# A change to a kernel

A Trainium2 kernel in Tile for eight cores. Each change is traced through the code before it is run; then its result is given, and at the end why.

## The inputs

From the reference program:

~~~python
D_MODEL = 1024
BATCH = 1
SEQ = 1024
DEPTH = 1
POOL_WINDOWS = (2, 4, 8, 16)
POOL_GROUPS = len(POOL_WINDOWS)
POOL_WIDTH = D_MODEL // 2
POOL_GROUP_DIM = POOL_WIDTH // POOL_GROUPS
HEAD_DIM = 64
N_Q_HEADS = D_MODEL // 128
N_KV_HEADS = 2
Q_PER_KV = N_Q_HEADS // N_KV_HEADS
ATTN_WIDTH = N_Q_HEADS * HEAD_DIM
KV_WIDTH = N_KV_HEADS * HEAD_DIM
WINDOW = 128
BLOCK = WINDOW
ROPE_THETA = 10000.0
N_BRANCHES = 2
IN_COLS = POOL_WIDTH + ATTN_WIDTH + 2 * KV_WIDTH + N_BRANCHES * D_MODEL
SPLITS = (POOL_WIDTH, POOL_WIDTH + ATTN_WIDTH, POOL_WIDTH + ATTN_WIDTH + KV_WIDTH,
          POOL_WIDTH + ATTN_WIDTH + 2 * KV_WIDTH)
N_GROUPS = 4
EXPERTS_PER_GROUP = 8
N_EXPERTS = N_GROUPS * EXPERTS_PER_GROUP
TOP_K = 2
D_EXPERT = D_MODEL // 2
MOE_BLOCK = 128
ALPHA = (2 * DEPTH) ** 0.25
BETA = (8 * DEPTH) ** -0.25
LN_EPS = 1e-5
kernel_name = "hybrid_pool_bandattn_hiermoe_encoder"
_drawn_inputs = setup_float32
def setup_float32(seed: int = 0) -> dict:
    key = jax.random.key(0)
    ks = jax.random.split(key, 24)
    n = jax.random.normal
    f32 = jnp.float32
    C = POOL_GROUP_DIM
    return {
        "x": n(ks[0], (BATCH, SEQ, D_MODEL), f32),
        "w_in": n(ks[1], (DEPTH, D_MODEL, IN_COLS), f32) * D_MODEL ** -0.5,
        "b_in": 0.02 * n(ks[2], (DEPTH, IN_COLS), f32),
        "w_pool_mix": n(ks[3], (DEPTH, POOL_GROUPS, C, C), f32) * C ** -0.5,
        "b_pool_mix": 0.02 * n(ks[4], (DEPTH, POOL_GROUPS, C), f32),
        "pool_scale": 1.0 + 0.1 * n(ks[5], (DEPTH, POOL_WIDTH), f32),
        "attn_sink": 0.5 * n(ks[6], (DEPTH, N_Q_HEADS), f32),
        "w_pool_br": n(ks[7], (DEPTH, POOL_WIDTH, D_MODEL), f32) * POOL_WIDTH ** -0.5,
        "w_attn_br": n(ks[8], (DEPTH, ATTN_WIDTH, D_MODEL), f32) * ATTN_WIDTH ** -0.5,
        "w_o": n(ks[9], (DEPTH, D_MODEL, D_MODEL), f32) * D_MODEL ** -0.5 * BETA,
        "ln1_g": 1.0 + 0.02 * n(ks[10], (DEPTH, D_MODEL), f32),
        "ln1_b": 0.02 * n(ks[11], (DEPTH, D_MODEL), f32),
        "w_router_group": n(ks[12], (DEPTH, D_MODEL, N_GROUPS), f32) * D_MODEL ** -0.5,
        "b_router_group": 0.01 * n(ks[13], (DEPTH, N_GROUPS), f32),
        "w_router_expert": n(ks[14], (DEPTH, D_MODEL, N_EXPERTS), f32) * D_MODEL ** -0.5,
        "b_router_expert": 0.01 * n(ks[15], (DEPTH, N_EXPERTS), f32),
        "w_gate": n(ks[16], (DEPTH, N_EXPERTS, D_MODEL, D_EXPERT), f32) * D_MODEL ** -0.5,
        "w_up": n(ks[17], (DEPTH, N_EXPERTS, D_MODEL, D_EXPERT), f32) * D_MODEL ** -0.5,
        "w_down": n(ks[18], (DEPTH, N_EXPERTS, D_EXPERT, D_MODEL), f32) * D_EXPERT ** -0.5 * BETA,
        "ln2_g": 1.0 + 0.02 * n(ks[19], (DEPTH, D_MODEL), f32),
        "ln2_b": 0.02 * n(ks[20], (DEPTH, D_MODEL), f32),
    }
def setup_float32(seed=0):
    import zlib
    import numpy as np
    out = dict(_drawn_inputs(seed))
    spreads = {}
    factors = {'b_in': 5.678,
     'b_pool_mix': 5.576,
     'attn_sink': 29.696,
     'b_router_group': 28.661,
     'b_router_expert': 23.646,
     'ln2_g': 8.05,
     'ln2_b': 8.368}
    for name, (base, spread) in spreads.items():
        noise = np.random.default_rng([zlib.crc32(name.encode()), seed]).standard_normal(out[name].shape)
        drawn = base * np.exp(spread * noise) if base else spread * noise
        out[name] = __import__('jax').numpy.asarray(drawn.astype(out[name].dtype))
    for name, factor in factors.items():
        out[name] = (out[name] * factor).astype(out[name].dtype)
    return out
def setup_inputs():
    return {k: jnp.asarray(v).astype(jnp.bfloat16) for k, v in setup_float32(0).items()}
~~~

## The kernel

This version passes the check below. Parts that the changes do not touch are left out, as marked.

~~~python
import numpy as np
import ml_dtypes
import concourse.bass as bass
import concourse.tile as tile
from concourse import mybir
from concourse.replica_groups import CoreAddress, get_dma_mask_from_physical, logical_to_physical_core_id
BF = mybir.dt.bfloat16
F32 = mybir.dt.float32
I32 = mybir.dt.int32
U32 = mybir.dt.uint32
ACT = mybir.ActivationFunctionType
ALU = mybir.AluOpType
AX = mybir.AxisListType
ALPHA = 2.0 ** 0.25
EPS = 1e-5
GRP = [list(range(8))]
CAPE = 192
CAPR = 96
NSLOT = 4 * CAPE
NB = NSLOT // 128
NR = 8 * CAPR
ALL3 = ("core_a", "core_b", "hbm")
def input_shard_spec():
    e = (None, ALL3, None, None)
    return {"w_gate": e, "w_up": e, "w_down": e}
def _tables():
    bf = ml_dtypes.bfloat16
    pos = np.arange(-128, 1152, dtype=np.float32)
    inv = (10000.0 ** (-np.arange(0, 64, 2, dtype=np.float32) / 64)).astype(np.float32)
    ang = (pos[:, None] * inv[None, :]).astype(np.float32)
    cs = np.concatenate([np.cos(ang), np.sin(ang)], axis=1).astype(np.float32)
    i = np.arange(128)
    mask = np.zeros((8, 128, 384), np.float32)
    mask[:, :, :128] = np.where(i[None, :] >= i[:, None], 0.0, -1e30)
    mask[:, :, 256:] = np.where(i[None, :] <= i[:, None], 0.0, -1e30)
    mask[0, :, :128] = -1e30
    mask[7, :, 256:] = -1e30
    own = np.zeros((8, 128, 4, 128), np.float32)
    halo = np.zeros((8, 16, 4, 128), np.float32)
    for c in range(8):
        for g, w in enumerate((2, 4, 8, 16)):
            for t in range(128):
                T = 128 * c + t
                lo, hi = max(T - w // 2, 0), min(T - w // 2 + w, 1024)
                for s in range(lo, hi):
                    r = s - 128 * c
                    if r < 0:
                        halo[c, r + 8, g, t] += 1.0 / (hi - lo)
                    elif r >= 128:
                        halo[c, 8 + r - 128, g, t] += 1.0 / (hi - lo)
                    else:
                        own[c, r, g, t] += 1.0 / (hi - lo)
                own[c, t, g, t] -= 1.0
    eb = np.zeros((8, 128, 4), np.float32)
    for c in range(8):
        eb[c] = 4 * c + np.arange(4)
    fx = np.zeros((128, 9 + 12), np.float32)
    fx[:, 0:9] = 4.0 * np.arange(9)
    fx[:, 10::2] = 4096.0
    ident = np.eye(128, dtype=np.float32)
    sel = np.zeros((14, 14, 128), np.float32)
    for r in range(14):
        sel[r, r] = 1.0
    upper = (i[:, None] < i[None, :]).astype(np.float32)
    iota = np.tile(np.arange(256, dtype=np.float32), (128, 1))
    tokc = np.zeros((128, 8, 4, 4), np.float32)
    tokc[:, :, :, 0] = i[:, None, None]
    tokc[:, :, :, 1] = 128.0 * np.arange(8)[None, :, None]
    tokc[:, :, :, 3] = (CAPR * np.arange(8) - 4096.0)[None, :, None]
    cb = np.concatenate([ident, upper, iota, tokc.reshape(128, 128)], axis=1)
    csw = cs.reshape(10, 128, 64)
    pf = np.zeros((8, 128, 196 + 21 + 128), np.float32)
    pb = np.zeros((8, 128, 896 + 512), np.float32)
    for c in range(8):
        pf[c, :, 0:192] = csw[c:c + 3].transpose(1, 0, 2).reshape(128, 192)
        pf[c, :, 192:196] = eb[c]
        pf[c, :, 196:217] = fx
        pf[c, :, 217:345] = ident
        pb[c, :, 0:384] = mask[c]
        pb[c, :, 384:896] = own[c].reshape(128, 512)
        pb[c, 0:16, 896:1408] = halo[c].reshape(16, 512)
    return pf, pb.astype(bf), cb.astype(bf), sel.reshape(14, 1792).astype(bf)
def kernel(tc, ins, outs):
    nc = tc.nc
    pf_np, pb_np, cb_np, sel_np = _tables()
    pf_d = nc.inline_tensor(pf_np, name="pf_tab")
    pb_d = nc.inline_tensor(pb_np, name="pb_tab")
    cb_d = nc.inline_tensor(cb_np, name="cb_tab")
    sel_d = nc.inline_tensor(sel_np, name="sel_tab")
    x = ins["x"]
    w_in = ins["w_in"][0]
    pid = nc.sync.partition_id()
    lpid = bass_max0(nc, pid)
    rpid = bass_min7(nc, pid)
    from contextlib import ExitStack
    with ExitStack() as st:
        pc = st.enter_context(tc.sbuf_pool(name="const", bufs=1))
        pw = st.enter_context(tc.sbuf_pool(name="wts", bufs=1))
        pk = st.enter_context(tc.sbuf_pool(name="work", bufs=1))
        pp = st.enter_context(tc.psum_pool(name="ps", bufs=8))
        dp = st.enter_context(tc.tile_pool(name="dram", bufs=1, space=bass.MemoryType.DRAM))
        def bank(dt=F32):
            n = 512 if dt == F32 else 1024
            return pp.tile([128, n], dt, name="bank")
        x1b = pk.tile([128, 1024], BF, name="x1b")
        xa1 = pk.tile([128, 1024], F32, name="xa1")
        keep = pk
        mix = ExitStack()
        pk = mix.enter_context(tc.sbuf_pool(name="mixer", bufs=1))
# ... lines 110 to 112 left out
        def bulk(out, in_, after=None):
            i = nc.sync.dma_start(out=out, in_=in_)
            if chain:
                tc.add_manual_dep(i.ins, chain[-1].ins.name, mybir.DependencyInfo(mybir.DependencyClass.NoSync, mybir.DependencyReason.DATA), reason="load order")
            if len(chain) >= 4:
                tc.add_manual_dep(i.ins, chain[-4].ins.name, mybir.DependencyInfo(mybir.DependencyClass.Sync, mybir.DependencyReason.DATA), reason="load pacing")
            if after is not None:
                tc.add_manual_dep(i.ins, getattr(after, "ins", after).name, mybir.DependencyInfo(mybir.DependencyClass.Sync, mybir.DependencyReason.DATA), reason="load after")
            chain.append(i)
        xr = pk.tile([128, 3, 1024], BF, name="xr")
        nc.sync.dma_start(out=xr[:, 1], in_=x[0, bass.ds(pid * 128, 128), :])
        nc.sync.dma_start(out=xr[:, 0], in_=x[0, bass.ds(lpid * 128, 128), :])
        nc.sync.dma_start(out=xr[:, 2], in_=x[0, bass.ds(rpid * 128, 128), :])
        cb = pc.tile([128, 640], BF, name="cb")
        nc.scalar.dma_start(out=cb[:], in_=cb_d[:, :])
        ident, upper, iota, tokc = cb[:, 0:128], cb[:, 128:256], cb[:, 256:512], cb[:, 512:640]
        wA = pw.tile([128, 8, 768], BF, name="wA")
        wP = pw.tile([128, 8, 512], BF, name="wP")
        wGp = [pw.tile([128, 16, 512], BF, name=f"wG{i}") for i in range(2)]
        wG = [wGp[0][:, 0:8], wGp[0][:, 8:16], wGp[1][:, 0:8], wGp[1][:, 8:16]]
        kview = lambda a, c0, c1: a[:, c0:c1].rearrange("(k p) f -> p k f", p=128)
        for h in range(2):
            bulk(wA[:, 4 * h:4 * h + 4], kview(w_in[512 * h:512 * h + 512], 512, 1280))
        sel = pc.tile([14, 1792], BF, name="sel")
        nc.scalar.dma_start(out=sel[:], in_=sel_d[:, :])
        rows = pc.tile([14, 512], BF, name="rows")
        nc.vector.memset(rows[:], 0.0)
        nc.scalar.dma_start(out=rows[0:1, :], in_=ins["b_in"][0:1, 512:1024])
        nc.scalar.dma_start(out=rows[1:2, 0:256], in_=ins["b_in"][0:1, 1024:1280])
        nc.scalar.dma_start(out=rows[2:6, :], in_=ins["b_in"][0, 1280:3328].rearrange("(r f) -> r f", f=512))
        for i, n in enumerate(("ln1_g", "ln1_b", "ln2_g", "ln2_b")):
            nc.scalar.dma_start(out=rows[6 + 2 * i:8 + 2 * i, :], in_=ins[n][0].rearrange("(r f) -> r f", f=512))
        pf = pc.tile([128, 345], F32, name="pf")
        nc.sync.dma_start(out=pf[:], in_=pf_d[bass.ds(pid, 1), :, :].rearrange("b p f -> p (b f)"))
        cs = pf[:, 0:192].rearrange("p (b f) -> p b f", b=3)
        eb, fx, idf = pf[:, 192:196], pf[:, 196:217], pf[:, 217:345]
        pbt = pc.tile([128, 1408], BF, name="pbt")
        nc.sync.dma_start(out=pbt[:], in_=pb_d[bass.ds(pid, 1), :, :].rearrange("b p f -> p (b f)"))
        mask, pown, phal = pbt[:, 0:384], pbt[:, 384:896], pbt[0:16, 896:1408]
        sink = pc.tile([128, 8], BF, name="sink")
        nc.scalar.dma_start(out=sink[:], in_=ins["attn_sink"][0:1, :].to_broadcast([128, 8]))
        sinkf = pc.tile([128, 8], F32, name="sinkf")
        nc.vector.tensor_copy(sinkf[:], sink[:])
        bulk(wP[:], kview(w_in, 0, 512))
        bulk(wG[0], kview(w_in, 1280, 1792))
        wmix = pw.tile([128, 4, 128], BF, name="wmix")
        bulk(wmix[:], ins["w_pool_mix"][0].rearrange("g c d -> c g d"))
        bmix = pc.tile([4, 128], BF, name="bmix")
        nc.scalar.dma_start(out=bmix[:], in_=ins["b_pool_mix"][0])
        psc = pc.tile([4, 128], BF, name="psc")
        nc.scalar.dma_start(out=psc[:], in_=ins["pool_scale"][0].rearrange("(g d) -> g d", g=4))
        bulk(wG[1], kview(w_in, 1792, 2304))
        wpb = pw.tile([128, 4, 1024], BF, name="wpb")
        bulk(wpb[:], ins["w_pool_br"][0].rearrange("(k p) f -> p k f", p=128))
        wrb = pc.tile([128, 8, 36], BF, name="wrb")
        bulk(wrb[:, :, 0:4], ins["w_router_group"][0].rearrange("(k p) f -> p k f", p=128))
        bulk(wrb[:, :, 4:36], ins["w_router_expert"][0].rearrange("(k p) f -> p k f", p=128))
        brb = pc.tile([1, 36], BF, name="brb")
        nc.scalar.dma_start(out=brb[:, 0:4], in_=ins["b_router_group"][0:1, :])
        nc.scalar.dma_start(out=brb[:, 4:36], in_=ins["b_router_expert"][0:1, :])
        for i in (2, 3):
            bulk(wG[i], kview(w_in, 1280 + 512 * i, 1792 + 512 * i))
        wab = pw.tile([128, 4, 1024], BF, name="wab")
        bulk(wab[:], ins["w_attn_br"][0].rearrange("(k p) f -> p k f", p=128))
        wo = pw.tile([128, 8, 1024], BF, name="wo")
        for h in range(2):
            bulk(wo[:, 4 * h:4 * h + 4], ins["w_o"][0][512 * h:512 * h + 512].rearrange("(k p) f -> p k f", p=128))
        xd = dp.tile([1024, 1024], BF, name="xd")
        ysd = dp.tile([NR, 1024], BF, name="ysd")
        zt = pc.tile([128, 256], BF, name="zt")
        nc.gpsimd.memset(zt[:], 0.0)
        def after(a, b, sync=False):
            cls = mybir.DependencyClass.Sync if sync else mybir.DependencyClass.NoSync
            tc.add_manual_dep(getattr(a, "ins", a), b.ins.name, mybir.DependencyInfo(cls, mybir.DependencyReason.DATA), reason="order")
        ones1 = pc.tile([1, 128], BF, name="ones1")
        nc.vector.memset(ones1[:], 1.0)
        ones1f = pc.tile([1, 128], F32, name="ones1f")
        nc.vector.memset(ones1f[:], 1.0)
        onesf = pc.tile([128, 128], F32, name="onesf")
        nc.gpsimd.memset(onesf[:], 1.0)
        onesb = pc.tile([128, 128], BF, name="onesb")
        nc.vector.memset(onesb[:], 1.0)
        eg, eu, ed = [], [], []
        def ealloc(e):
            t = pw.tile([128, 16, 512], BF, name=f"egu{e}", tag=("egu0", "egu1", "wG0", "wG1")[e])
            eg.append(t[:, 0:8])
            eu.append(t[:, 8:16])
            ed.append(pw.tile([128, 4, 1024], BF, name=f"ed{e}", tag=("ed0", "ed1", "wP", "wab")[e]))
        ealloc(0)
        ealloc(1)
        def load_gu(e, after=None, part=range(4)):
            for c in part:
                h = c // 2
                kk = slice(4 * h, 4 * h + 4)
                w, n = ((eg, "w_gate"), (eu, "w_up"))[c % 2]
                bulk(w[e][:, kk], ins[n][0, e, 512 * h:512 * h + 512].rearrange("(k p) f -> p k f", p=128), after)
        def load_d(e, after=None):
            for h in range(2):
                bulk(ed[e][:, 2 * h:2 * h + 2], ins["w_down"][0, e, 256 * h:256 * h + 256].rearrange("(k p) f -> p k f", p=128), after)
        load_gu(0)
        load_d(0)
        load_gu(1)
        PEO = tc.manual_schedule(engines={mybir.EngineType.PE})
        PEO.__enter__()
        warm = bank()
        for i in range(30):
            nc.tensor.matmul(warm[:, 0:128], lhsT=onesb[:], rhs=onesb[:], start=True, stop=True)
        xT = {}
        def xtrans(b):
            ps = bank(BF)
            for k in range(8):
                nc.tensor.transpose(ps[:, 128 * k:128 * k + 128], xr[:, b, 128 * k:128 * k + 128], ident)
            t = pk.tile([128, 8, 128], BF, name=f"xT{b}")
            nc.vector.tensor_copy(t[:].rearrange("p k f -> p (k f)"), ps[:])
            xT[b] = t
        for b in (1, 0, 2):
            xtrans(b)
        xTh = pk.tile([128, 8, 16], BF, name="xTh")
        nc.gpsimd.tensor_copy(xTh[:, :, 0:8], xT[0][:, :, 120:128])
        nc.gpsimd.tensor_copy(xTh[:, :, 8:16], xT[2][:, :, 0:8])
        xa = pk.tile([128, 1024], F32, name="xa")
        nc.gpsimd.tensor_scalar(xa[:], xr[:, 1], ALPHA, None, op0=ALU.mult)
        def proj(out, lhs, w, n, boff=None, ks=range(8)):
            for k in ks:
                nc.tensor.matmul(out, lhsT=lhs[:, k], rhs=w[:, k], start=(k == 0), stop=(k == 7 and boff is None))
            if boff is not None and 7 in ks:
                nc.tensor.matmul(out, lhsT=sel[:, 128 * boff:128 * boff + 128], rhs=rows[:, 0:n], start=False, stop=True)
        psq = bank()
        pskv = [bank(), bank(), bank()]
        for ks in (range(0, 4), range(4, 8)):
            for b in range(3):
                proj(pskv[b][:, 0:256], xT[b][:], wA[:, :, 512:768], 256, 1, ks)
            proj(psq[:, 0:512], xT[1][:], wA[:, :, 0:512], 512, 0, ks)
        qr = pk.tile([128, 4, 2, 64], BF, name="qr")
        kr = pk.tile([128, 3, 2, 64], BF, name="kr")
        vv = pk.tile([128, 3, 128], BF, name="vv")
        def rope(src, b, H):
            cosb = cs[:, b, 0:32].unsqueeze(1).to_broadcast([128, 2 * H, 32])
            sinb = cs[:, b, 32:64].unsqueeze(1).to_broadcast([128, 2 * H, 32])
            a = p2.tile([128, H, 2, 32], F32, name=f"ra{H}") if H == 2 else pk.tile([128, H, 2, 32], F32, name=f"ra{H}")
            s = p2.tile([128, H, 2, 32], F32, name=f"rs{H}") if H == 2 else pk.tile([128, H, 2, 32], F32, name=f"rs{H}")
            src2 = src.rearrange("p (h r) -> p h r", r=32)
            nc.vector.tensor_tensor(a[:].rearrange("p h t r -> p (h t) r"), src2, cosb, op=ALU.mult)
            nc.vector.tensor_tensor(s[:].rearrange("p h t r -> p (h t) r"), src2, sinb, op=ALU.mult)
            return a, s
        for b in range(3):
            a, s = rope(pskv[b][:, 0:128], b, 2)
# ... lines 260 to 271 left out
        ub = pk.tile([128, 512], BF, name="ub")
        nc.scalar.copy(ub[:], pu[:])
        ps = bank(BF)
        for b in range(3):
            nc.tensor.transpose(ps[:, 128 * b:128 * b + 128], kr[:, b].rearrange("p v d -> p (v d)"), ident)
        kT = pk.tile([128, 384], BF, name="kT")
        nc.vector.tensor_copy(kT[:], ps[:, 0:384])
        ps = bank(BF)
        for j in range(4):
            nc.tensor.transpose(ps[:, 128 * j:128 * j + 128], qr[:, j].rearrange("p v d -> p (v d)"), ident)
        qT = pk.tile([128, 4, 128], BF, name="qT")
        nc.vector.tensor_copy(qT[:].rearrange("p j t -> p (j t)"), ps[:, 0:512])
        mx = pk.tile([128, 8], F32, name="mx")
        nmx = pk.tile([128, 8], F32, name="nmx")
        lsum = pk.tile([128, 8], F32, name="lsum")
        P = {}
        def score(h):
            v, j = h // 4, h % 4
            ps = bank()
            nc.tensor.matmul(ps[:, 0:384], lhsT=qT[64 * v:64 * v + 64, j], rhs=kT[64 * v:64 * v + 64, :], start=True, stop=True)
            sm = p2.tile([128, 384], F32, name="sm")
            nc.vector.tensor_tensor_reduce(out=sm[:], in0=ps[:, 0:384], in1=mask, scale=0.125, scalar=sinkf[:, h:h + 1],
                                           op0=ALU.add, op1=ALU.max, accum_out=mx[:, h:h + 1])
            nc.gpsimd.tensor_scalar(nmx[:, h:h + 1], mx[:, h:h + 1], -1.0, None, op0=ALU.mult)
            pb = p4.tile([128, 384], BF, name="P")
            nc.scalar.activation(pb[:], sm[:], ACT.Exp, bias=nmx[:, h:h + 1], scale=1.0, accum_out=lsum[:, h:h + 1])
            P[h] = pb
        PTs = {}
        def ptrans(h):
            ps = bank(BF)
            for b in range(3):
                nc.tensor.transpose(ps[:, 128 * b:128 * b + 128], P[h][:, 128 * b:128 * b + 128], ident)
            PT = p2.tile([128, 384], BF, name="PT")
            if h % 2:
                nc.scalar.copy(PT[:], ps[:, 0:384])
            else:
                nc.vector.tensor_copy(PT[:], ps[:, 0:384])
            PTs[h] = PT
        def pv(h):
            v = h // 4
            for b in range(3):
                nc.tensor.matmul(po[:, 64 * h:64 * h + 64], lhsT=PTs[h][:, 128 * b:128 * b + 128], rhs=vv[:, b, 64 * v:64 * v + 64],
                                 start=(b == 0), stop=(b == 2))
        gt = pk.tile([128, 4, 512], BF, name="gt")
        def gate(i):
            ps = bank()
            proj(ps[:], xT[1][:], wG[i], 512, 2 + i)
            nc.scalar.activation(gt[:, i], ps[:], ACT.Tanh, scale=0.5)
        po = bank()
        score(0)
# ... lines 322 to 324 left out
        uh = pk.tile([16, 512], BF, name="uh")
# ... lines 326 to 329 left out
        for g in range(4):
            gs = slice(128 * g, 128 * g + 128)
            nc.tensor.matmul(pq[:, gs], lhsT=ub[:, gs], rhs=pown[:, gs], start=True, stop=False)
            nc.tensor.matmul(pq[:, gs], lhsT=uh[:, gs], rhs=phal[:, gs], start=False, stop=True)
        pT = pk.tile([128, 512], BF, name="pT")
# ... lines 335 to 343 left out
        bsT = pk.tile([128, 80], F32, name="bsT")
# ... lines 345 to 348 left out
        br = pc.tile([1, 36], F32, name="br")
# ... lines 350 to 354 left out
        mT = pk.tile([128, 4, 128], BF, name="mT")
# ... lines 356 to 365 left out
        a0 = pk.tile([128, 1024], BF, name="a0", tag="xT0")
        a1 = pk.tile([128, 1024], BF, name="a1", tag="xT2")
        def branch(lhs, w, dst, gi, h):
            hs = slice(512 * h, 512 * h + 512)
            ps = bank()
            for k in range(4):
                nc.tensor.matmul(ps[:], lhsT=lhs[:, k], rhs=w[:, k, hs], start=(k == 0), stop=(k == 3))
            nc.vector.scalar_tensor_tensor(dst[:, hs], in0=gt[:, gi], scalar=1.0, in1=ps[:], op0=ALU.add, op1=ALU.mult)
# ... lines 374 to 388 left out
        gW = keep.tile([128, 8, 72], F32, name="gW")
# ... lines 390 to 394 left out
        es = pk.tile([128, 8], F32, name="es")
# ... lines 396 to 398 left out
        rl = pk.tile([128, 8], F32, name="rl")
        nc.vector.reciprocal(rl[:], lsum[:])
        ob = pk.tile([128, 8, 64], BF, name="ob")
# ... lines 402 to 406 left out
        rc = pk.tile([128, 72], F32, name="rc")
        nc.scalar.copy(rc[:], pcc[:, 0:72])
        ps = bank(BF)
# ... lines 410 to 412 left out
        oT = pk.tile([128, 4, 128], BF, name="oT")
        nc.vector.tensor_copy(oT[:].rearrange("p k t -> p (k t)"), ps[:, 0:512])
        mgT = pk.tile([128, 8, 128], BF, name="mgT")
        def merge(h):
            ps = bank()
            for k in range(4):
                ks = slice(512 * h + 128 * k, 512 * h + 128 * k + 128)
                nc.tensor.matmul(ps[:, 128 * k:128 * k + 128], lhsT=a0[:, ks], rhs=ident, start=True, stop=False)
                nc.tensor.matmul(ps[:, 128 * k:128 * k + 128], lhsT=a1[:, ks], rhs=ident, start=False, stop=True)
            mv_ = mgT[:, 4 * h:4 * h + 4].rearrange("p k t -> p (k t)")
            nc.vector.tensor_copy(mv_[:, 0:256], ps[:, 0:256])
            nc.scalar.copy(mv_[:, 256:512], ps[:, 256:512])
# ... lines 425 to 427 left out
        merge(1)
        def bcast(row):
            o = []
            for h in range(2):
                ps = bank()
                nc.tensor.matmul(ps[:], lhsT=sel[:, 128 * (6 + 2 * row + h):128 * (7 + 2 * row + h)], rhs=rows[:], start=True, stop=True)
                o.append(ps)
            return o
        def ln_stats(p2, xp, stt):
            mv = p2.tile([128, 2], F32, name="mv")
            nc.vector.bn_aggr(mv[:], stt[:].rearrange("p a b -> p (a b)"))
            ve = p2.tile([128, 1], F32, name="ve")
            nc.gpsimd.tensor_scalar(ve[:], mv[:, 1:2], EPS, None, op0=ALU.add)
            rs = p2.tile([128, 1], F32, name="rs")
            nc.gpsimd.tensor_tensor(rs[:], ve[:], mhalf[:], op=ALU.pow)
            return mv, rs
        mhalf = pc.tile([128, 1], F32, name="mhalf")
        nc.vector.memset(mhalf[:], -0.5)
        xp = pk.tile([128, 1024], F32, name="xp")
        stt = p2.tile([128, 2, 6], F32, name="bst")
        pso = [bank(), bank()]
        pl = bank()
        xpT = pk.tile([128, 8, 128], F32, name="xpT", tag="xr")
        def wo_mm(h, ks):
            hs = slice(512 * h, 512 * h + 512)
            for k in ks:
                nc.tensor.matmul(pso[h][:], lhsT=mgT[:, k], rhs=wo[:, k, hs], start=(k == 0), stop=(k == 7))
            if 7 in ks:
                nc.vector.scalar_tensor_tensor(xp[:, hs], in0=pso[h][:], scalar=0.5, in1=xa[:, hs], op0=ALU.mult, op1=ALU.add)
                nc.vector.bn_stats(stt[:, h], xp[:, hs])
        def rt_T(h):
            ps = bank()
            for k in range(4):
                ks = 512 * h + 128 * k
                nc.tensor.transpose(ps[:, 128 * k:128 * k + 128], xp[:, ks:ks + 128], idf)
            xv = xpT[:, 4 * h:4 * h + 4].rearrange("p k t -> p (k t)")
            nc.scalar.copy(xv[:, 0:256], ps[:, 0:256])
            nc.vector.tensor_copy(xv[:, 256:512], ps[:, 256:512])
        def rt_L(h):
            for k in range(4 * h, 4 * h + 4):
                nc.tensor.matmul(pl[:, 0:36], lhsT=xpT[:, k], rhs=gW[:, k, 0:36], start=(k == 0), stop=(k == 7))
        wo_mm(0, range(8))
        wo_mm(1, range(0, 5))
        with tc.high_priority(offset=40):
# ... lines 472 to 474 left out
        with tc.high_priority(offset=40):
            rt_T(1)
        G = bcast(0)
        Bb = bcast(1)
        rt_L(1)
        mv, rs = ln_stats(p2, xp, stt)
        nrs = p2.tile([128, 1], F32, name="nrs")
        nc.gpsimd.tensor_scalar(nrs[:], rs[:], -1.0, None, op0=ALU.mult)
        lg0 = pk.tile([128, 36], F32, name="lg0")
        lg = keep.tile([128, 36], F32, name="lg")
        with tc.high_priority():
            nc.vector.scalar_tensor_tensor(lg0[:], in0=rc[:, 0:36], scalar=mv[:, 0:1], in1=pl[:, 0:36], op0=ALU.mult, op1=ALU.subtract)
            nc.vector.scalar_tensor_tensor(lg[:], in0=lg0[:], scalar=nrs[:], in1=rc[:, 36:72], op0=ALU.mult, op1=ALU.add)
            gpad = keep.tile([128, 8], F32, name="gpad")
            nc.gpsimd.memset(gpad[:], -3e38)
            nc.vector.tensor_copy(gpad[:, 0:4], lg[:, 0:4])
            gm = keep.tile([128, 8], F32, name="gm")
            nc.vector.max(gm[:], gpad[:])
            gi_ = keep.tile([128, 8], U32, name="gidx")
            nc.vector.max_index(gi_[:], gm[:], gpad[:])
            gif = keep.tile([128, 1], F32, name="gif")
            nc.vector.tensor_copy(gif[:], gi_[:, 0:1])
            pen = keep.tile([128, 4], F32, name="pen")
            nc.vector.tensor_scalar(pen[:], iota[:, 0:4], gif[:], -1e30, op0=ALU.not_equal, op1=ALU.mult)
            el = keep.tile([128, 4, 8], F32, name="el")
            nc.vector.tensor_tensor(el[:], lg[:, 4:36].rearrange("p (g e) -> p g e", g=4), pen[:].unsqueeze(2).to_broadcast([128, 4, 8]), op=ALU.add)
            elf = el[:].rearrange("p g e -> p (g e)")
            tv = keep.tile([128, 8], F32, name="tv")
            nc.vector.max(tv[:], elf)
            ti = keep.tile([128, 8], U32, name="ti")
            nc.vector.max_index(ti[:], tv[:], elf)
            eid = keep.tile([128, 2], F32, name="eid")
            eid_i = nc.vector.tensor_copy(eid[:], ti[:, 0:2])
        tmp = pk.tile([128, 1024], F32, name="lntmp", tag="gt")
# ... lines 509 to 521 left out
        def x_ag(h):
            hs = slice(512 * h, 512 * h + 512)
            with tc.collective(replica_groups=GRP, shared_outs=[xd[:, hs]], sems=1, stream=f"x{h}") as cc:
                (rx,) = cc.sems
                inc = cc.remote_dma_broadcast_einops(xd[:, hs], x1b[:, hs], remote_sem=rx, repeat="R p f -> S (R p) f")
                t = cc.last_trigger
                cc.wait_inc(rx, inc, acquire=[xd[:, hs]])
            return t
        x_ag(0)
        aeid = keep.tile([128, 8, 2], F32, name="aeid")
        with tc.collective(replica_groups=GRP, shared_outs=[aeid[:]], sems=1, stream="i") as cc:
            (ri,) = cc.sems
            inc = cc.remote_dma_broadcast_einops(aeid[:], eid[:], remote_sem=ri, repeat="R p f -> S p R f")
            cc.wait_inc(ri, inc, acquire=[aeid[:]])
        x_trig = x_ag(1)
        PEO.__exit__(None, None, None)
        ealloc(2)
        ealloc(3)
        ysz = ysd[:].rearrange("(p i) f -> p i f", p=128)
        def zfill(i, after=None):
            bulk(ysz[:, 3 * i:3 * i + 3].rearrange("p i (c f) -> p (i c) f", f=256), zt[:].unsqueeze(1).to_broadcast([128, 12, 256]), after)
        load_d(1, x_trig)
        zfill(0)
        mix.close()
        pk = st.enter_context(tc.sbuf_pool(name="moe", bufs=1, reuse_waits="tile"))
        p2 = st.enter_context(tc.sbuf_pool(name="moe2", bufs=2, reuse_waits="tile"))
        PEO = tc.manual_schedule(engines={mybir.EngineType.PE})
        PEO.__enter__()
        ngm = pk.tile([128, 1], F32, name="ngm")
        nc.gpsimd.tensor_scalar(ngm[:], gm[:, 0:1], -1.0, None, op0=ALU.mult)
        gex = pk.tile([128, 4], F32, name="gex")
        gs_ = pk.tile([128, 1], F32, name="gsum")
        nc.scalar.activation(gex[:], lg[:, 0:4], ACT.Exp, bias=ngm[:], scale=1.0, accum_out=gs_[:])
        wk = pk.tile([128, 2], F32, name="wk")
        d1 = pk.tile([128, 1], F32, name="d1")
        nc.gpsimd.tensor_tensor(d1[:], tv[:, 1:2], tv[:, 0:1], op=ALU.subtract)
        ex = pk.tile([128, 1], F32, name="ex")
        nc.scalar.activation(ex[:], d1[:], ACT.Exp)
        den = pk.tile([128, 1], F32, name="den")
# ... lines 561 to 564 left out
        cm = pk.tile([128, 3, 8], BF, name="cm")
        nc.gpsimd.memset(cm[:], 0.0)
        cor = pk.tile([128, 2], F32, name="cor")
        ge = pk.tile([128, 2, 9], F32, name="ge")
# ... lines 569 to 575 left out
        rp = pk.tile([128, 2, 8], F32, name="rp")
        nc.vector.tensor_tensor(rp[:], cm[:, 1:3], pr[:, 0:16].rearrange("p (a b) -> p a b", a=2), op=ALU.mult)
        rk = pk.tile([128, 2], F32, name="rk")
        nc.vector.tensor_reduce(rk[:], rp[:], axis=AX.X, op=ALU.add)
        rov = pk.tile([128, 2], F32, name="rov")
# ... lines 581 to 584 left out
        m0 = pk.tile([128, 8, 4], F32, name="m0")
        m1 = pk.tile([128, 8, 4], F32, name="m1")
        mmp = pk.tile([128, 15, 4], BF, name="mmp")
        nc.gpsimd.memset(mmp[:], 0.0)
        cc01 = pk.tile([128, 3, 8], BF, name="cc01")
        nc.gpsimd.memset(cc01[:], 0.0)
        inf = pk.tile([128, 8, 4, 4], BF, name="infb")
# ... lines 592 to 599 left out
        cf = pk.tile([128, 2, 8], F32, name="cf")
# ... lines 601 to 611 left out
        for t in range(8):
            nc.tensor.matmul(pcnt[:, 0:4], lhsT=onesb[:], rhs=mm[:, t], start=(t == 0), stop=(t == 7))
        posm = pk.tile([128, 8, 4], F32, name="posm")
        posmf = posm[:].rearrange("p t e -> p (t e)")
        nc.vector.tensor_scalar(posmf, mmf, -8192.0, 8192.0, op0=ALU.mult, op1=ALU.add)
        nc.vector.tensor_tensor(posmf, posmf, pp_[:, 0:32], op=ALU.add)
        tp = pk.tile([128, 2, 8], F32, name="tp")
        tpf = tp[:].rearrange("p a b -> p (a b)")
        nc.vector.tensor_scalar(tpf, pt_[:, 0:16], CAPR - 0.5, 4096.0, op0=ALU.is_gt, op1=ALU.mult)
        nc.vector.tensor_tensor(tpf, tpf, pt_[:, 0:16], op=ALU.add)
        nc.vector.tensor_tensor(m0[:], m0[:], tp[:, 0].unsqueeze(2).to_broadcast([128, 8, 4]), op=ALU.mult)
        nc.vector.tensor_tensor(m1[:], m1[:], tp[:, 1].unsqueeze(2).to_broadcast([128, 8, 4]), op=ALU.mult)
        nc.vector.tensor_tensor(inf[:, :, :, 2], m0[:], m1[:], op=ALU.add)
        cnt = pk.tile([128, 4], I32, name="cnt")
        nc.vector.tensor_scalar(cnt[:], pcnt[:, 0:4], float(CAPE), 1.0, op0=ALU.min, op1=ALU.max)
        xTs = pw.tile([128, 8, NSLOT], BF, name="xTs", tag="wA")
        xg4 = pw.tile([128, 4, 1024], BF, name="xg4", tag="wpb")
        yT = pk.tile([128, 8, NSLOT], BF, name="yT")
        pi = bank()
        piv = pi[:, 0:24].rearrange("p (b c) -> p b c", b=6)
        sf = pk.tile([128, 6, 2], F32, name="sf")
        ix = pk.tile([128, 6, 2], I32, name="ix")
        ixc = fx[:, 9:21].rearrange("p (b c) -> p b c", b=6)
        gat = []
        def slots(e):
            oh = []
            for t in range(8):
                o = p2.tile([128, CAPE], BF, name=f"oh{t}")
                nc.vector.tensor_scalar(o[:], iota[:, 0:CAPE], posm[:, t, e:e + 1], None, op0=ALU.is_equal)
                oh.append(o)
            b0 = 3 * (e // 2)
# ... lines 643 to 645 left out
            for b in ((b0,) if e % 2 == 0 else (b0 + 1, b0 + 2)):
                nc.vector.tensor_reduce(sf[:, b], piv[:, b].rearrange("p (o s) -> p o s", s=2), axis=AX.X, op=ALU.add)
                nc.vector.tensor_tensor(ix[:, b], sf[:, b], ixc[:, b], op=ALU.add)
        def gather(b):
            gat.append(nc.gpsimd.indirect_dma_start(out=xg4[:, b % 4], out_offset=None, in_=xd[:],
                                                    in_offset=bass.IndirectOffsetOnAxis(ap=ix[:, b, 0:1], axis=0)))
        def xload(b):
            for h, cp in ((0, nc.vector.tensor_copy), (1, nc.scalar.copy)):
                ps = bank(BF)
                for k in range(4 * h, 4 * h + 4):
                    nc.tensor.transpose(ps[:, 128 * (k % 4):128 * (k % 4) + 128], xg4[:, b % 4, 128 * k:128 * k + 128], ident)
                cp(xTs[:, 4 * h:4 * h + 4, 128 * b:128 * b + 128], ps[:, 0:512].rearrange("p (k t) -> p k t", k=4))
        for e in range(4):
# ... lines 659 to 662 left out
        load_gu(2, gat[2], range(0, 2))
        nreg = [nc.tensor.value_load(cnt[0:1, e:e + 1], min_val=1, max_val=CAPE) for e in range(4)]
        shp = [nc.tensor.shape_register(e) for e in range(4)]
        nc.tensor.move_shape(shp, [[(1, n)] for n in nreg])
        def dyn(ap, e, k):
            return ap if k == 0 else ap.shape_from_register(shp[e])
        hTs = {}
        sc = []
        def gateup(e):
            es_ = slice(CAPE * e, CAPE * e + CAPE)
            hT = p2.tile([128, 4, CAPE], BF, name="hT")
            hTs[e] = hT
            for m in range(4):
                pg, pu_ = bank(), bank()
                for w, dst in ((eg, pg), (eu, pu_)):
                    for k in range(8):
                        nc.tensor.matmul(dyn(dst[:, 0:CAPE], e, k), lhsT=w[e][:, k, 128 * m:128 * m + 128],
                                         rhs=dyn(xTs[:, k, es_], e, k), start=(k == 0), stop=(k == 7))
                th = p2.tile([128, CAPE], F32, name="th")
                nc.scalar.activation(th[:], pg[:, 0:CAPE], ACT.Tanh, scale=0.5)
                nc.vector.scalar_tensor_tensor(th[:], in0=th[:], scalar=1.0, in1=pg[:, 0:CAPE], op0=ALU.add, op1=ALU.mult)
                nc.vector.tensor_tensor(hT[:, m], th[:], pu_[:, 0:CAPE], op=ALU.mult)
        def down(e):
            es_ = slice(CAPE * e, CAPE * e + CAPE)
            for dd in range(4):
                ps = bank()
                pv_ = ps[:].rearrange("p (a n) -> p a n", a=2)
                for a in range(2):
                    d = 2 * dd + a
                    for k in range(4):
                        nc.tensor.matmul(dyn(pv_[:, a, 0:CAPE], e, k), lhsT=ed[e][:, k, 128 * d:128 * d + 128],
                                         rhs=dyn(hTs[e][:, k, :], e, k), start=(k == 0), stop=(k == 3))
                if dd % 2:
                    nc.vector.tensor_copy(yT[:, 2 * dd:2 * dd + 2, es_], pv_[:, :, 0:CAPE])
                else:
                    nc.scalar.copy(yT[:, 2 * dd:2 * dd + 2, es_], pv_[:, :, 0:CAPE])
        def back(b):
            yb = p2.tile([128, 1024], BF, name="yb")[:] if b < 2 else xg4[:, b % 4]
            for h, cp in ((0, nc.vector.tensor_copy), (1, nc.scalar.copy)):
                ps = bank(BF)
                for k in range(4 * h, 4 * h + 4):
                    nc.tensor.transpose(ps[:, 128 * (k % 4):128 * (k % 4) + 128], yT[:, k, 128 * b:128 * b + 128], ident)
                cp(yb[:, 512 * h:512 * h + 512], ps[:, 0:512])
            i = nc.gpsimd.indirect_dma_start(out=ysd[:], out_offset=bass.IndirectOffsetOnAxis(ap=ix[:, b, 1:2], axis=0), in_=yb, in_offset=None,
                                         bounds_check=NR - 1, oob_is_err=False)
            for o in sc:
                tc.declare_no_dep(i.ins, o.ins, reason="the blocks hold different rows")
            sc.append(i)
        xload(0)
        xload(1)
        gather(4)
        gather(5)
        load_gu(2, None, range(2, 4))
        load_d(2)
        load_gu(3)
        load_d(3)
        nri = pk.tile([128, NR], F32, name="nri")
        nc.gpsimd.iota(nri[:], [[1, NR]], base=0, channel_multiplier=0, allow_small_or_imprecise_dtypes=True)
        st0 = pk.tile([128, NR], BF, name="st0")
        st1 = pk.tile([128, NR], BF, name="st1")
        nc.vector.tensor_scalar(st0[:], nri[:], rk[:, 0:1], wk[:, 0:1], op0=ALU.is_equal, op1=ALU.mult)
        nc.vector.tensor_scalar(st1[:], nri[:], rk[:, 1:2], wk[:, 1:2], op0=ALU.is_equal, op1=ALU.mult)
        nc.vector.tensor_tensor(st0[:], st0[:], st1[:], op=ALU.add)
        gateup(0)
        xload(2)
        gateup(1)
        down(0)
        xload(3)
        xload(4)
        down(1)
        back(0)
        gateup(2)
        back(1)
        back(2)
        xload(5)
        down(2)
        gateup(3)
        back(3)
        S = pk.tile([CAPR, 8, 128], BF, name="S")
        ps = bank(BF)
        for r in range(8):
            nc.tensor.transpose(ps[0:CAPR, 128 * r:128 * r + 128], st0[:, CAPR * r:CAPR * r + CAPR], ident)
        nc.scalar.copy(S[:].rearrange("p r t -> p (r t)"), ps[0:CAPR, :])
        down(3)
        back(4)
        back(5)
        G = bcast(2)
        Bb = bcast(3)
        rec = pw.tile([CAPR, 8, 1024], BF, name="rec", tag="wo")
        xp2 = pk.tile([128, 1024], F32, name="xp2")
        stt = p2.tile([128, 2, 6], F32, name="bst")
        warm = bank()
        for i in range(36):
            nc.tensor.matmul(warm[:], lhsT=ident, rhs=eg[3][:, i % 8], start=True, stop=True)
        with tc.collective(replica_groups=GRP, shared_outs=[rec[:]], sems=2, stream="y") as cc:
            incs = []
            for h in range(2):
                hs = slice(512 * h, 512 * h + 512)
                incs.append(cc.remote_dma_broadcast_einops(rec[:, :, hs], ysd[:, hs], remote_sem=cc.sems[h], rearrange="R (S p) f -> S p R f"))
                for o in sc:
                    after(cc.last_trigger, o, sync=True)
            for h in range(2):
                hs = slice(512 * h, 512 * h + 512)
                cc.wait_inc(cc.sems[h], incs[h], acquire=[rec[:, :, hs]])
        for h in range(2):
            hs = slice(512 * h, 512 * h + 512)
            ps = bank()
            for r in range(8):
                nc.tensor.matmul(ps[:], lhsT=S[:, r], rhs=rec[:, r, hs], start=(r == 0), stop=(r == 7))
            nc.vector.tensor_tensor(xp2[:, hs], ps[:], xa1[:, hs], op=ALU.add)
            nc.vector.bn_stats(stt[:, h], xp2[:, hs])
        PEO.__exit__(None, None, None)
        fo = pk.tile([128, 1024], BF, name="fo")
        mv, rs = ln_stats(p2, xp2, stt)
        tmp = pk.tile([128, 1024], F32, name="lntmp", tag="nri2")
        for h in range(2):
            hs = slice(512 * h, 512 * h + 512)
            nc.vector.scalar_tensor_tensor(tmp[:, hs], in0=xp2[:, hs], scalar=mv[:, 0:1], in1=G[h][:], op0=ALU.subtract, op1=ALU.mult)
        for h in range(2):
            hs = slice(512 * h, 512 * h + 512)
            nc.vector.scalar_tensor_tensor(fo[:, hs], in0=tmp[:, hs], scalar=rs[:], in1=Bb[h][:], op0=ALU.mult, op1=ALU.add)
        fin = pw.tile([128, 8, 1024], BF, name="fin", tag="egu0")
        with tc.collective(replica_groups=GRP, shared_outs=[fin[:]], sems=1, stream="o") as cc:
            for arm in tc.SwitchCoreId([mybir.EngineType.Pool, mybir.EngineType.SP]):
                me = arm.logical % 8
                to = logical_to_physical_core_id(arm.logical - me, arm.node_id_4)
                adr = CoreAddress.from_physical(to)
                mask = get_dma_mask_from_physical(arm.pa.phys, to)
                cc.remote_dma(fin[:, me], fo[:], remote_sem=cc.sems[0], pid=adr.pnc, routing_id=adr.rid, dma_engine_mask=mask)
                if me == 0:
                    base = arm.logical - me
                    n = sum(bin(get_dma_mask_from_physical(logical_to_physical_core_id(base + r, arm.node_id_4), to)).count("1") for r in range(8))
                    cc.wait_inc(cc.sems[0], n, acquire=[fin[:]])
                    nc.sync.dma_start(out=outs[0][0].rearrange("(r p) f -> p r f", p=128), in_=fin[:])
def bass_max0(nc, pid):
    return nc.s_assert_within(pid - (pid > 0), 0, 7, skip_runtime_bounds_check_because="pid is 0..7 and the result is clamped")
def bass_min7(nc, pid):
    return nc.s_assert_within(pid + (pid < 7), 0, 7, skip_runtime_bounds_check_because="pid is 0..7 and the result is clamped")
~~~

## The check

Each version is built for the chip and then run in the instruction-level simulator with its race detector on. The run must end, and the outputs must be finite and agree with the reference within bounds. A version can fail by a data race, a semaphore race, a deadlock, NaN or inf, wrong values, a read of memory that it has not written, or a refusal by the build. The simulator fills memory that was never written with NaN and refuses most reads of bytes that still belong to an earlier tile. Tile gives a tile its slot at its first write; tiles of one tag take their slots in the order in which the code first writes them, while other ready work may be reordered; a deadlock over slots is found when the kernel is built.

## Change 1, to the kernel above

~~~diff
--- before.py
+++ after.py
@@ -19,10 +19,8 @@
 NSLOT = 4 * CAPE
 NB = NSLOT // 128
 NR = 8 * CAPR
-ALL3 = ("core_a", "core_b", "hbm")
 def input_shard_spec():
-    e = (None, ALL3, None, None)
-    return {"w_gate": e, "w_up": e, "w_down": e}
+    return {}
 def _tables():
     bf = ml_dtypes.bfloat16
     pos = np.arange(-128, 1152, dtype=np.float32)
@@ -69,13 +67,14 @@
     tokc[:, :, :, 3] = (CAPR * np.arange(8) - 4096.0)[None, :, None]
     cb = np.concatenate([ident, upper, iota, tokc.reshape(128, 128)], axis=1)
     csw = cs.reshape(10, 128, 64)
-    pf = np.zeros((8, 128, 196 + 21 + 128), np.float32)
+    pf = np.zeros((8, 128, 196 + 21 + 128 + 8), np.float32)
     pb = np.zeros((8, 128, 896 + 512), np.float32)
     for c in range(8):
         pf[c, :, 0:192] = csw[c:c + 3].transpose(1, 0, 2).reshape(128, 192)
         pf[c, :, 192:196] = eb[c]
         pf[c, :, 196:217] = fx
         pf[c, :, 217:345] = ident
+        pf[c, :, 345:353] = np.arange(8) < c
         pb[c, :, 0:384] = mask[c]
         pb[c, :, 384:896] = own[c].reshape(128, 512)
         pb[c, 0:16, 896:1408] = halo[c].reshape(16, 512)
@@ -142,10 +141,10 @@
         nc.scalar.dma_start(out=rows[2:6, :], in_=ins["b_in"][0, 1280:3328].rearrange("(r f) -> r f", f=512))
         for i, n in enumerate(("ln1_g", "ln1_b", "ln2_g", "ln2_b")):
             nc.scalar.dma_start(out=rows[6 + 2 * i:8 + 2 * i, :], in_=ins[n][0].rearrange("(r f) -> r f", f=512))
-        pf = pc.tile([128, 345], F32, name="pf")
+        pf = pc.tile([128, 353], F32, name="pf")
         nc.sync.dma_start(out=pf[:], in_=pf_d[bass.ds(pid, 1), :, :].rearrange("b p f -> p (b f)"))
         cs = pf[:, 0:192].rearrange("p (b f) -> p b f", b=3)
-        eb, fx, idf = pf[:, 192:196], pf[:, 196:217], pf[:, 217:345]
+        eb, fx, idf, ltile = pf[:, 192:196], pf[:, 196:217], pf[:, 217:345], pf[:, 345:353]
         pbt = pc.tile([128, 1408], BF, name="pbt")
         nc.sync.dma_start(out=pbt[:], in_=pb_d[bass.ds(pid, 1), :, :].rearrange("b p f -> p (b f)"))
         mask, pown, phal = pbt[:, 0:384], pbt[:, 384:896], pbt[0:16, 896:1408]
@@ -205,10 +204,10 @@
                 h = c // 2
                 kk = slice(4 * h, 4 * h + 4)
                 w, n = ((eg, "w_gate"), (eu, "w_up"))[c % 2]
-                bulk(w[e][:, kk], ins[n][0, e, 512 * h:512 * h + 512].rearrange("(k p) f -> p k f", p=128), after)
+                bulk(w[e][:, kk], ins[n][0, bass.ds(pid * 4 + e, 1), 512 * h:512 * h + 512].rearrange("o (k p) f -> p (o k) f", p=128), after)
         def load_d(e, after=None):
             for h in range(2):
-                bulk(ed[e][:, 2 * h:2 * h + 2], ins["w_down"][0, e, 256 * h:256 * h + 256].rearrange("(k p) f -> p k f", p=128), after)
+                bulk(ed[e][:, 2 * h:2 * h + 2], ins["w_down"][0, bass.ds(pid * 4 + e, 1), 256 * h:256 * h + 256].rearrange("o (k p) f -> p (o k) f", p=128), after)
         load_gu(0)
         load_d(0)
         load_gu(1)
@@ -731,6 +730,43 @@
         xload(4)
         down(1)
         back(0)
+        io32 = iota[:, 0:32]
+        oa = pk.tile([128, 2, 8, 32], BF, name="oa")
+        for k in range(2):
+            nc.vector.tensor_tensor(oa[:, k], aeid[:, :, k:k + 1].to_broadcast([128, 8, 32]), io32.unsqueeze(1).to_broadcast([128, 8, 32]), op=ALU.is_equal)
+        nc.vector.tensor_tensor(oa[:, 0], oa[:, 0], oa[:, 1], op=ALU.add)
+        oo = pk.tile([128, 2, 32], F32, name="oo")
+        nc.vector.tensor_tensor(oo[:], eid[:].unsqueeze(2).to_broadcast([128, 2, 32]), io32.unsqueeze(1).to_broadcast([128, 2, 32]), op=ALU.is_equal)
+        os_ = pk.tile([128, 32], BF, name="os_")
+        nc.vector.tensor_tensor(os_[:], oo[:, 0], oo[:, 1], op=ALU.add)
+        pct = bank()
+        nc.tensor.matmul(pct[:, 0:256], lhsT=onesb[:], rhs=oa[:, 0].rearrange("p t e -> p (t e)"), start=True, stop=True)
+        nc.tensor.matmul(pct[:, 256:288], lhsT=upper, rhs=os_[:], start=True, stop=True)
+        ctl = pk.tile([128, 8, 32], F32, name="ctl")
+        nc.vector.tensor_tensor(ctl[:], pct[:, 0:256].rearrange("p (t e) -> p t e", t=8), ltile.unsqueeze(2).to_broadcast([128, 8, 32]), op=ALU.mult)
+        pos_ = pk.tile([128, 32], F32, name="pos_")
+        nc.vector.tensor_reduce(pos_[:], ctl[:].rearrange("p t e -> p e t"), axis=AX.X, op=ALU.add)
+        nc.vector.tensor_tensor(pos_[:], pos_[:], pct[:, 256:288], op=ALU.add)
+        epm = pk.tile([128, 2, 32], F32, name="epm")
+        nc.vector.tensor_tensor(epm[:], oo[:], pos_[:].unsqueeze(1).to_broadcast([128, 2, 32]), op=ALU.mult)
+        ep_ = pk.tile([128, 2], F32, name="ep_")
+        nc.vector.tensor_reduce(ep_[:], epm[:], axis=AX.X, op=ALU.add)
+        nc.vector.tensor_scalar(ep_[:], ep_[:], CAPE - 0.5, None, op0=ALU.is_gt)
+        nc.vector.tensor_tensor(ep_[:], ep_[:], rov[:], op=ALU.max)
+        nc.vector.tensor_scalar(ep_[:], ep_[:], 1.0, None, op0=ALU.min)
+        wd2 = pk.tile([128, 2], F32, name="wd2")
+        nc.vector.tensor_tensor(wd2[:], ep_[:], wk[:], op=ALU.mult)
+        Wd = pk.tile([128, 32], F32, name="Wd")
+        nc.vector.tensor_scalar(Wd[:], oo[:, 0], wd2[:, 0:1], None, op0=ALU.mult)
+        nc.vector.scalar_tensor_tensor(Wd[:], in0=oo[:, 1], scalar=wd2[:, 1:2], in1=Wd[:], op0=ALU.mult, op1=ALU.add)
+        nz = pk.tile([128, 32], BF, name="nz")
+        nc.vector.tensor_scalar(nz[:], Wd[:], 0.0, None, op0=ALU.is_gt)
+        nc.tensor.matmul(pct[:, 288:320], lhsT=onesb[:], rhs=nz[:], start=True, stop=True)
+        fl = pk.tile([1, 33], I32, name="fl")
+        nc.vector.tensor_copy(fl[:, 0:32], pct[0:1, 288:320])
+        flf = pk.tile([1, 1], F32, name="flf")
+        nc.vector.tensor_reduce(flf[:], pct[0:1, 288:320], axis=AX.X, op=ALU.add)
+        nc.vector.tensor_copy(fl[:, 32:33], flf[:])
         gateup(2)
         back(1)
         back(2)
@@ -764,6 +800,44 @@
             for h in range(2):
                 hs = slice(512 * h, 512 * h + 512)
                 cc.wait_inc(cc.sems[h], incs[h], acquire=[rec[:, :, hs]])
+        xg_ = pw.tile([128, 16, 512], BF, name="xgu", tag="egu0")
+        xd_ = pw.tile([128, 4, 1024], BF, name="xdn", tag="ed0")
+        xs_ = pw.tile([128, 6144], BF, name="xscr", tag="wA")
+        xo = xs_[:, 0:1024].rearrange("p (k t) -> p k t", k=8)
+        hb = xs_[:, 1024:1536]
+        hx = xs_[:, 1536:2048].rearrange("p (k t) -> p k t", k=4)
+        th = xs_[:, 2048:3072].bitcast(F32)
+        wcol = pk.tile([128, 1], F32, name="wcol")
+        ndrop = nc.values_load(fl[0:1, 32:33], min_val=0, max_val=256)
+        with tc.If(ndrop > 0):
+            ps = bank(BF)
+            for k in range(8):
+                nc.tensor.transpose(ps[:, 128 * k:128 * k + 128], x1b[:, 128 * k:128 * k + 128], ident)
+            nc.vector.tensor_copy(xo.rearrange("p k t -> p (k t)"), ps[:])
+            with tc.For_i(0, 32) as ei:
+                fe = nc.values_load(fl[0:1, bass.ds(ei, 1)], min_val=0, max_val=128)
+                with tc.If(fe > 0):
+                    for q, n in enumerate(("w_gate", "w_up")):
+                        nc.sync.dma_start(out=xg_[:, 8 * q:8 * q + 8], in_=ins[n][0, bass.ds(ei, 1)].rearrange("o (k p) f -> p (o k) f", p=128))
+                    nc.sync.dma_start(out=xd_[:], in_=ins["w_down"][0, bass.ds(ei, 1)].rearrange("o (k p) f -> p (o k) f", p=128))
+                    nc.vector.tensor_copy(wcol[:], Wd[:, bass.ds(ei, 1)])
+                    pg, pu_ = bank(), bank()
+                    for q, dst in enumerate((pg, pu_)):
+                        for k in range(8):
+                            nc.tensor.matmul(dst[:], lhsT=xo[:, k], rhs=xg_[:, 8 * q + k], start=(k == 0), stop=(k == 7))
+                    nc.scalar.activation(th, pg[:], ACT.Tanh, scale=0.5)
+                    nc.vector.scalar_tensor_tensor(th, in0=th, scalar=1.0, in1=pg[:], op0=ALU.add, op1=ALU.mult)
+                    nc.vector.tensor_tensor(hb, th, pu_[:], op=ALU.mult)
+                    ps = bank(BF)
+                    for k in range(4):
+                        nc.tensor.transpose(ps[:, 128 * k:128 * k + 128], hb[:, 128 * k:128 * k + 128], ident)
+                    nc.vector.tensor_copy(hx.rearrange("p k t -> p (k t)"), ps[:, 0:512])
+                    for h in range(2):
+                        ps = bank()
+                        for k in range(4):
+                            nc.tensor.matmul(ps[:], lhsT=hx[:, k], rhs=xd_[:, k, 512 * h:512 * h + 512], start=(k == 0), stop=(k == 3))
+                        hs = slice(512 * h, 512 * h + 512)
+                        nc.vector.scalar_tensor_tensor(xa1[:, hs], in0=ps[:], scalar=wcol[:], in1=xa1[:, hs], op0=ALU.mult, op1=ALU.add)
         for h in range(2):
             hs = slice(512 * h, 512 * h + 512)
             ps = bank()
~~~

### Trace

**Step 1, the diff in order.**
1. `input_shard_spec` returns `{}`; every core sees all 32 experts.
2. `pf` grows from 345 to 353 columns; `ltile` is columns 345:353.
3. `load_gu` and `load_d` index DRAM with `bass.ds(pid * 4 + e, 1)`.
4. After `back(0)`: thirteen new tiles are declared in this hunk and the next (`oa` to `flf`, then `wcol`), one PSUM bank `pct`, and three matmuls on PE.
5. After the "y" collective: `xg_` (tag egu0), `xd_` (ed0), `xs_` (wA), then `tc.If(ndrop > 0)` around a 32-trip `For_i` with an inner `If`, accumulating into `xa1`.

**Step 2, the weight loads.** Core 0 with e=0 reads expert 0; core 3 with e=1 reads 13; core 7 with e=3 reads 31, the last of 32. `eb[c] = 4 * c + np.arange(4)` names the same experts, so loads and routing agree. The slice is [1,512,512], and `"o (k p) f -> p (o k) f"` gives [128,4,512], matching `w[e][:, kk]`. For `load_d`, 256 rows give [128,2,1024], matching `ed[e][:, 2*h:2*h+2]`. `bulk` issues on `nc.sync`, where `pid` was taken. Closed.

**Step 3, the table.** 196+21+128+8 = 353 equals the tile width. `pf[c, :, 345:353] = np.arange(8) < c` is all zero on core 0, has three ones on core 3 and seven on core 7. The whole tile is written by one DMA before any read. Closed.

**Step 4, who writes the operands of the counting block?** `aeid` is acquired by collective "i"; `eid` is written by `eid_i`; both live in `keep`, which outlives the mixer. `wk` belongs to `moe`. `rov` has its writer in unprinted lines 581 to 584. Clamping by `max` then `min 1.0` fits an overflow mark of 0 or a large number, but its polarity cannot be read from the print.

**Step 5, the arithmetic.** `oa[:, k]` is [128,8,32] from two broadcasts, exact 0/1 in bf16. The ones-matmul counts each expert per tile: 256 columns. `upper` holds i<j, so columns 256:288 hold the earlier tokens of the own tile. `ctl` masks by `ltile`, the view `"p t e -> p e t"` with axis X sums over tiles, and `pos_` adds the prefix. The position is compared with CAPE-0.5 = 191.5. Mean load is 2048/32 = 64 per expert and 256/8 = 32 per core pair against 96, so drops are unlikely on these inputs, though the print does not show the actual counts. With no drop, and `rov` an overflow mark, `wd2`, `Wd` and `nz` are zero, `fl` is all zero, and `ndrop` is 0.

**Step 6, PSUM use of `pct`.** Can the second and third `start=True` harm the first? The Trainium skill says `first_mm` clears bits over the bank but leaves the data. Each group is one matmul on disjoint columns 0:256, 256:288, 288:320, so nothing later accumulates on cleared bits. Vector reads of 0:288 precede the third matmul through `nz`, which derives from them; Tile orders same-bank access anyway. All readers of PSUM are on Vector, and no instruction takes two PSUM tensors. Legal.

**Step 7, does PE order plus banks block?** PE is manual order: the third matmul waits for the Vector chain, which needs only the first two matmuls and older tiles. `pct` takes one of eight slots until `flf`; `gateup(2)` needs two at a time. No Vector step in the chain needs a later PE result. No cycle there.

**Step 8, SBUF space, in bytes per partition.** Weights: wA 12288, wP 8192, wG0/wG1 32768, wpb 8192, wab 8192, wo 16384, egu0/1 32768, ed0/1 16384, wmix 1024: 136192. Constants: cb 1280, sel 3584, rows 1024, pf 1412, pbt 2816, wrb 576, zt 512, ones and onesf 1536, the rest about 900: 13640. `keep`: x1b 2048, xa1 4096, gW 2304, small about 700: 9148. That makes 158980. `moe`: yT 12288, nri 3072, st0/st1 3072, S 2048, xp2 4096, fo 2048, lntmp 4096, small tiles about 2000: 32720. `moe2` doubled: oh 6144, hT 3072, th 1536, yb 4096, small about 400: 15248. Old total with `moe` and `moe2` 206948. New: oa 1024, ctl 1024, oo 256, epm 256, pos_ 128, Wd 128, fl 132 and six small ones about 250 after padding: about 3200. Sum 210148 against about 208 KiB. By this sum the `moe` phase fits by about 2.7 KB, with the small tiles estimated from their printed shapes.

**Step 9, reused tags.** xgu is 16×512, the egu0 shape; `eg[0]` was last read in `gateup(0)`. ed0 was last read in `down(0)`. wA holds 6144 elements, and `xTs` was last read in `gateup(3)`. All earlier users precede the If. `fin` later takes egu0, after `xg_` in code order, and is announced through `shared_outs`, so a peer's write belongs to the tile that follows `xg_`. `warm` reads `eg[3]`, which is tag wG1, untouched.

**Step 10, the If by shapes.** `xo` occupies 0:1024, `hb` 1024:1536, `hx` 1536:2048, `th` 2048:3072 seen as 512 floats: disjoint. Trip ei=0 loads w_gate to `xg_[:, 0:8]` and w_up to `8:16`; ei=31 is the last expert. Each output is 512 fp32, one bank. Banks live: G two, Bb two, then `pg`, `pu_`, `ps`: seven of eight. (tanh+1)·g is the same doubled SiLU as in `gateup`, so `wk` weighs both alike. `xa1` is read by the later `xp2` add, ordered by tile tracking. `x1b` was last used as a broadcast source and keeps its data.

**Step 11, untaken branch.** With `ndrop` 0, no engine touches `xg_`, `xd_`, `xs_` or `wcol`, and nothing outside the If reads them, so no unwritten bytes are read. `fl[0:1, 32:33]` is written by `tensor_copy(fl[:, 32:33], flf[:])` before the load. Tiles declared outside and first written inside nested control flow, under a PE manual schedule, rest on builder behaviour that is not printed; the Trainium skill does not say.

**Step 12, weighing.** No fault follows from the printed lines. The narrowest quantity is the space margin of step 8. The riskiest access is the first write of `xg_` into egu0 inside the loop, closed by the last read of `eg[0]` in `gateup(0)`, which stands before the If in the code. Remaining doubts are `rov`'s polarity and the builder's treatment of slots within the conditional loop. The forecast is a pass.

Verdict before the run: it passes the check (chance of passing: 64 in 100).

### Result

The version deadlocked.

~~~text
concourse.bass_interp.DeadlockException: Deadlock detected!
Tile bank_1908 (needed by I-1907, BassTileConditionalBlock from kernel.py::812) is waiting for a slot of tag 'bank' (without tag= or offset=, a tile's tag is its name) of pool 'ps' (bufs=8); only 4 of that tag's slots are held (by bank_1834, bank_1836, bank_1838, bank_1840), but this control-flow block can't start until as many are free as its body uses.
If the tiles on a line above must be live at the same time, raise bufs= for their tag or give some of them another tag.
Core 0, ins I-1989, InstMatmult from kernel.py::845 deadlocked waiting for instruction I-1907, BassTileConditionalBlock from kernel.py::812 to start in instruction I-1989
Core 0, ins I-1989, InstMatmult from kernel.py::845 deadlocked waiting for instruction I-1909, InstMatmult from kernel.py::815 to start in instruction I-1989
Core 0, ins I-1989, InstMatmult from kernel.py::845 deadlocked waiting for instruction I-1983, InstMatmult from kernel.py::838 to start in instruction I-1989
Core 0, ins I-1990, InstMatmult from kernel.py::845 deadlocked waiting for instruction I-1909, InstMatmult from kernel.py::815 to start in instruction I-1990
Core 0, ins I-1990, InstMatmult from kernel.py::845 deadlocked waiting for instruction I-1983, InstMatmult from kernel.py::838 to start in instruction I-1990
Core 0, ins I-1990, InstMatmult from kernel.py::845 deadlocked waiting for instruction I-1989, InstMatmult from kernel.py::845 to start in instruction I-1990
Core 0, ins I-1991, InstMatmult from kernel.py::845 deadlocked waiting for instruction I-1990, InstMatmult from kernel.py::845 to start in instruction I-1991
Core 0, ins I-1992, InstMatmult from kernel.py::845 deadlocked waiting for instruction I-1909, InstMatmult from /op
~~~

## Trying a fix

The first line says that the block at line 812, `with tc.If(ndrop > 0):`, cannot start: four `bank` slots are held, and it needs as many free as its body uses. With `bufs=8` four are free, so the body uses at least five. It makes six `bank()` tiles: `ps` for `xo`, `pg`, `pu_`, `ps` for `hx`, and one `ps` per half. Step 10 counted only simultaneous tiles. The four held are `G` and `Bb`, written before the block and read only in the last layer norm. The line 845 matmuls follow the block in the manual PE order, so that norm can never release them. The message is cut in its last line. A repair must free those slots before the `If`. Calling `bcast(2)` and `bcast(3)` after it suffices; reusing banks inside would rest on how the body is counted.

~~~diff
--- before.py
+++ after.py
@@ -783,6 +783,4 @@
         back(4)
         back(5)
-        G = bcast(2)
-        Bb = bcast(3)
         rec = pw.tile([CAPR, 8, 1024], BF, name="rec", tag="wo")
         xp2 = pk.tile([128, 1024], F32, name="xp2")
@@ -839,4 +837,6 @@
                         hs = slice(512 * h, 512 * h + 512)
                         nc.vector.scalar_tensor_tensor(xa1[:, hs], in0=ps[:], scalar=wcol[:], in1=xa1[:, hs], op0=ALU.mult, op1=ALU.add)
+        G = bcast(2)
+        Bb = bcast(3)
         for h in range(2):
             hs = slice(512 * h, 512 * h + 512)
~~~

Before the block every older bank, `warm` included, has its last use, so all eight slots can be free against at most six needed. After it, `G`, `Bb` and the two final `ps` need six. `sel` and `rows` stay live, and no SBUF is added. The remaining risk is a fault that the deadlock hid: the tiles first written inside the conditional loop, the values of the drop counts, or the reuse of `egu0` by `fin`. A pass is likelier than not. Chance of passing: 76 in 100.

The patched version passed the check.

The run confirms that freeing the four banks before the block cures the deadlock for the check; the patched version was not run on a chip. It does not show whether the body counts as five or six banks. All of change 1 is kept. Given up is the chance to run the `bcast` matmuls before the block. By the message's rule, "A repair must free those slots" was too strict: a body that needs no more than the four free banks could start as well. Reusing banks inside the body is that other place to mend, which no run tested.

## Why change 1 failed

The rule stands in the message: a control-flow block "can't start until as many are free as its body uses". It waits for the whole number, whatever `ndrop` is. Before the change, `G` and `Bb` stood at the same place, but the only control flow behind them, `tc.SwitchCoreId`, takes no bank, so each later `bank()` needed only a single freed slot.

On a chip. The build stops while the instructions are being ordered, so no program exists and nothing reaches a chip.

The trace in hindsight. Step 10 went wrong: "Banks live: G two, Bb two, then `pg`, `pu_`, `ps`: seven of eight." It counted a live peak, as for straight code, and assumed without checking that a conditional block can start and take slots one by one. Six calls in the printed body and four held banks make ten against `bufs=8`; that count was available before the run, and was reason enough to doubt a pass.

The same step never asked when `G` and `Bb` are released. Step 7 searched for a bank cycle only around `pct`.

Step 11 left tiles "first written inside nested control flow" to builder behaviour that is not printed; step 12 named "slots within the conditional loop" as a doubt and still forecast a pass. Step 12 also called the space margin of step 8 the narrowest quantity, and the first write of `xg_` the riskiest access. The PSUM banks were the quantity that ran out; the patched version passed with the SBUF tiles and the write of `xg_` unchanged.

To carry over. When a change puts a Tile `If` or loop into code that already holds tiles of a tag which the body also uses, as `bank` here, count that tag's tiles in the whole body, as an upper bound, against the slots left free by tiles held across it. Then check whether those tiles can be released only by work behind the block.
